# A change to a kernel

A Trainium2 kernel in raw Bass. Each change is traced through the code before it is run; then its result is given, and at the end why.

## The inputs

From the reference program:

~~~python
D_MODEL = 1024
BATCH = 1
SEQ = 512
DEPTH = 1
HEAD_DIM = 64
HEADS_PER_GROUP = 4
DILATION_GROUPS = ((128, 1), (512, 4), (2048, 16))
N_GROUPS = len(DILATION_GROUPS)
N_ATTN_HEADS = N_GROUPS * HEADS_PER_GROUP
ATTN_WIDTH = N_ATTN_HEADS * HEAD_DIM
ATTN_OUT_WIDTH = HEADS_PER_GROUP * HEAD_DIM
QUERY_BLOCK = 128
CONV_WIDTH = D_MODEL // 2
CONV_KERNEL = 31
N_BRANCHES = 2
SPLIT_POINTS = (ATTN_WIDTH, 2 * ATTN_WIDTH, 3 * ATTN_WIDTH, 3 * ATTN_WIDTH + 2 * CONV_WIDTH)
IN_COLS = 3 * ATTN_WIDTH + 2 * CONV_WIDTH + N_BRANCHES * D_MODEL
N_BUCKETS = 32
MAX_DISTANCE = 2048
N_EXPERTS = 16
N_EXPERT_GROUPS = 4
EXPERTS_PER_GROUP = N_EXPERTS // N_EXPERT_GROUPS
TOP_K = 2
D_FF_EXPERT = D_MODEL
MOE_BLOCK = 128
ALPHA = (2 * DEPTH) ** 0.25
BETA = (8 * DEPTH) ** -0.25
LN_EPS = 1e-5
kernel_name = "hybrid_dilated_attn_conformer_grouped_moe_deepnorm"
_drawn_inputs = setup_inputs
def setup_inputs(seed: int = 0) -> dict:
    key = jax.random.key(seed)
    ks = jax.random.split(key, 18)
    f32 = jnp.float32
    def nrm(k, shape, fan_in, scale=1.0):
        return jax.random.normal(k, shape, f32) * (scale * fan_in ** -0.5)
    def gain(k, shape):
        return 1.0 + 0.02 * jax.random.normal(k, shape, f32)
    def small(k, shape):
        return 0.02 * jax.random.normal(k, shape, f32)
    x = jax.random.normal(ks[0], (BATCH, SEQ, D_MODEL), f32)
    w_in = nrm(ks[1], (DEPTH, D_MODEL, IN_COLS), D_MODEL)
    w_in = w_in.at[..., 2 * ATTN_WIDTH:3 * ATTN_WIDTH].multiply(BETA)
    return {
        "x": x,
        "w_in": w_in,
        "w_attn_out": nrm(ks[2], (DEPTH, ATTN_OUT_WIDTH, D_MODEL), ATTN_OUT_WIDTH),
        "w_conv_out": nrm(ks[3], (DEPTH, CONV_WIDTH, D_MODEL), CONV_WIDTH),
        "w_o": nrm(ks[4], (DEPTH, D_MODEL, D_MODEL), D_MODEL, BETA),
        "conv_w": nrm(ks[5], (DEPTH, CONV_KERNEL, CONV_WIDTH), CONV_KERNEL),
        "conv_b": small(ks[6], (DEPTH, CONV_WIDTH)),
        "conv_ln_g": gain(ks[7], (DEPTH, CONV_WIDTH)),
        "conv_ln_b": small(ks[8], (DEPTH, CONV_WIDTH)),
        "ln_mix_g": gain(ks[9], (DEPTH, D_MODEL)),
        "ln_mix_b": small(ks[10], (DEPTH, D_MODEL)),
        "expert_w_gate_up": nrm(ks[11], (DEPTH, N_EXPERTS, D_MODEL, 2 * D_FF_EXPERT), D_MODEL, BETA),
        "expert_w_down": nrm(ks[12], (DEPTH, N_EXPERTS, D_FF_EXPERT, D_MODEL), D_FF_EXPERT, BETA),
        "ln_ffn_g": gain(ks[13], (DEPTH, D_MODEL)),
        "ln_ffn_b": small(ks[14], (DEPTH, D_MODEL)),
        "router_w": nrm(ks[15], (D_MODEL, N_EXPERTS), D_MODEL),
        "rel_bias": 0.5 * jax.random.normal(ks[16], (N_BUCKETS, N_ATTN_HEADS), f32),
    }
def setup_inputs(seed=0):
    import zlib
    import numpy as np
    out = dict(_drawn_inputs(seed))
    spreads = {}
    factors = {'conv_b': 6.404,
     'conv_ln_g': 25.363,
     'conv_ln_b': 64.631,
     'ln_ffn_g': 20.876,
     'ln_ffn_b': 21.752,
     'rel_bias': 20.761,
     'ln_mix_b': 2.702,
     'w_attn_out': 3.86}
    for name, (base, spread) in spreads.items():
        noise = np.random.default_rng([zlib.crc32(name.encode()), seed]).standard_normal(out[name].shape)
        drawn = base * np.exp(spread * noise) if base else spread * noise
        out[name] = __import__('jax').numpy.asarray(drawn.astype(out[name].dtype))
    for name, factor in factors.items():
        out[name] = (out[name] * factor).astype(out[name].dtype)
    return out
~~~

## The kernel

This version passes the check below. Parts that the changes do not touch are left out, as marked.

~~~python
from contextlib import ExitStack
import math
import numpy as np
import concourse.bass as bass
from concourse import mybir
F32 = mybir.dt.float32
F32R = mybir.dt.float32r
I32 = mybir.dt.int32
ALU = mybir.AluOpType
ACT = mybir.ActivationFunctionType
AX = mybir.AxisListType
P = 128
D = 1024
S = 512
NT = S // P
KT = D // P
HD = 64
NG = 3
DIL = (1, 4, 16)
HPG = 4
GW = HPG * HD
AW = NG * GW
CW = D // 2
CT = CW // P
TAPS = 31
NBUCKET = 32
MAXDIST = 2048
NE = 16
EG = 4
FF = D
IN_COLS = 3 * AW + 2 * CW + 2 * D
ALPHA = 2.0 ** 0.25
EPS = 1e-5
NEG = -1.0e30
GTW = 384
CH = 2048
CC = CH // KT
RM, HM = 3, 2
RE, HE = 12, 3
GU, DN = 8, 4
MAXBLK = 24
TAB = 32
def mixer_chunks():
    q0, k0, v0, u0, g0 = 0, AW, 2 * AW, 3 * AW, 3 * AW + 2 * CW
    out = []
    for half in range(2):
        out += [("in", u0 + half * CC), ("in", u0 + CW + half * CC)]
    for g in range(NG):
        out += [("in", q0 + g * GW), ("in", k0 + g * GW), ("in", v0 + g * GW)]
    out += [("in", g0 + D + c * CC) for c in range(4)]
    out += [("in", g0 + c * CC) for c in range(4)]
    out += [("conv", 0), ("conv", 1), ("attn", 0)]
    out += [("o", c) for c in range(4)]
    return out
CHUNKS = mixer_chunks()
NM = len(CHUNKS)
U_STEPS = range(0, 8)
QKV_STEPS = range(8, 26)
G1_STEPS = range(26, 34)
G0_STEPS = range(34, 42)
CONV_STEPS = range(42, 50)
ATTN_STEPS = range(50, 58)
UNITS = NG * NT
UNIT_STEP = [14 + u if u < 4 else 20 + u - 4 if u < 8 else 26 + u - 8 for u in range(UNITS)]
STEP_UNIT = {s: u for u, s in enumerate(UNIT_STEP)}
def chunk_of_step(s):
    if s < 42:
        return s // 2, s % 2 == 0, s % 2 == 1
    if s < 50:
        return 21 + (s - 42) // 4, (s - 42) % 4 == 0, (s - 42) % 4 == 3
    return 23, s == 50, s == 57
# ... lines 72 to 86 left out
CONV_PLAN = conv_plan()
STEP_END = [s for s in range(58) if chunk_of_step(s)[2]]
def tokens(row, g, i):
    return row[..., i * P:(i + 1) * P] if g == 0 else row[..., i::4]
def build(nc, x, w_in, w_attn_out, w_conv_out, w_o, conv_w, conv_b, conv_ln_g, conv_ln_b,
# ... lines 92 to 94 left out
    with ctx:
        base = (nc.sbuf_base + 63) // 64 * 64
        KB = 1024
        def at(name, shape, dt, kb):
            return nc.alloc_sbuf_tensor_at(name, shape, dt, offset=base + int(kb * KB)).ap()
        def sem(name):
            return ctx.enter_context(nc.semaphore(name))
# ... lines 102 to 130 left out
        RAW_KB = (32, 40, 48, 160, 176.5, 144, 152, 0, 8, 16, 24, 184.5)
# ... lines 132 to 147 left out
        def tiny(name, shape, dt=F32):
            n = int(np.prod(shape[1:])) * 4
            t = at(name, shape, dt, small[0])
            small[0] += (n + 31) // 32 * 32 / KB
            return t
# ... lines 153 to 180 left out
        sel = tiny("sel", [P, NT, NE])
        c4 = tiny("c4", [P, 8, NT])
        gwt = tiny("gwt", [P, 2, NT])
        vt = tiny("vt", [P, NE, NT, 3])
        cum = tiny("cum", [P, NT, NE])
# ... lines 186 to 201 left out
        ps = ctx.enter_context(nc.psum_tensor("ps", [P, 8, S], F32)).ap()
        gtab = nc.dram_tensor("gtab", [NG * HPG, P, GTW], F32).ap()
        x1d = nc.dram_tensor("x1d", [S, D], F32).ap()
        yd = nc.dram_tensor("yd", [2 * S, D], F32).ap()
# ... lines 206 to 236 left out
        xe_zero, ones_set, lnf_in = sem("xe_zero"), sem("ones_set"), sem("lnf_in")
        bv, idv, sel_blk, idx_mm, idx_ready, xe_in, xe_T, xeh_ready, xel_ready = (
            sem(n) for n in ("bv", "idv", "sel_blk", "idx_mm", "idx_ready", "xe_in", "xe_T", "xeh_ready", "xel_ready"))
        silu_done, he_ready, he_T, heh_ready, hel_ready, ye_ready, y_out = (
            sem(n) for n in ("silu_done", "he_ready", "he_T", "heh_ready", "hel_ready",
# ... lines 242 to 257 left out
        def mixer_source(n):
            kind, c = CHUNKS[n]
            if kind == "in":
                return win_v[:, :, c:c + CC]
            if kind == "conv":
                return wco_v[:, :, c * 512:(c + 1) * 512]
            if kind == "attn":
                return wao_v
            return wo_v[:, 2 * c:2 * c + 2, :]
        def mixer_shape(tile, n):
            kind, _ = CHUNKS[n]
            k = {"in": KT, "conv": CT, "attn": 2, "o": 2}[kind]
            return tile.rearrange("p (k c) -> p k c", k=k)
        M_USES = [len(range(s, NM, RM)) for s in range(RM)] + [0] * (RE - RM)
        def landed(b, q):
            return b * 16 + 16 * (M_USES[q % RE] + q // RE + 1)
        block = ctx.enter_context(nc.Block())
        @block.sync
        def _(sp):
            def fetch(q, src):
                dst = raw_e[q % RE]
                if len(src.shape) == 3:
                    dst = dst.rearrange("p (k c) -> p k c", k=2)
                sp.dma_start(dst, src).then_inc(raw_in[q % RE], 16)
            def load(b, q, src):
                sp.wait_ge(lo_ready, b * 12 + (NM + q - RE + 1))
                fetch(q, src)
            def block_chunks(b, cur, prev):
                for c in range(GU):
                    load(b, GU + c, expert(wgu_v, cur)[c])
                for c in range(DN):
                    load(b, 2 * GU + c, expert(wdn_v, prev)[c])
            def expert(v, e):
                return v[e] if isinstance(e, int) else v[bass.ds(e, 1)].rearrange(
                    "a c p n -> (a c) p n" if len(v.shape) == 4 else "a c p k n -> (a c) p k n")
# ... lines 293 to 313 left out
            for c in range(GU):
# ... lines 315 to 319 left out
                else:
                    load(0, GU + c, wgu_v[1, c])
            for c in range(DN):
                load(0, 2 * GU + c, wdn_v[0, c])
            with sp.Fori(2, NE) as i:
                block_chunks(i - 1, i, i - 1)
            sp.wait_ge(tables, 1)
            nblk = sp.value_load(eti[0:1, TAB - 1:TAB], min_val=0, max_val=MAXBLK - 1 - NE) + NE
            with sp.If(nblk > NE):
                with sp.Fori(NE, nblk) as i:
                    cur = sp.value_load(eti[0:1, bass.ds(i, 1)], min_val=0, max_val=NE - 1)
                    prev = sp.value_load(eti[0:1, bass.ds(i - 1, 1)], min_val=0, max_val=NE - 1)
                    block_chunks(i - 1, cur, prev)
            final = sp.value_load(eti[0:1, bass.ds(nblk - 1, 1)], min_val=0, max_val=NE - 1)
            for c in range(DN):
                load(nblk - 1, GU + c, expert(wdn_v, final)[c])
            sp.wait_ge(lo_ready, nblk * 12 + (NM - RE + 6 + 1))
            for j, v in enumerate((ln_ffn_g, ln_ffn_b)):
                sp.dma_start(lnf[:, j], bass.AP(v.tensor, 0, [[0, P], [1, D]])).then_inc(lnf_in, 16)
            sp.wait_ge(y_out, nblk * 16)
            for t in range(NT):
                sp.dma_start(yt[t], yd_v[t]).then_inc(yt_in[t], 16)
# ... lines 342 to 349 left out
        def _(pool):
# ... lines 351 to 369 left out
            pool.wait_ge(gt_out, 16 * NG)
            for a in range(2):
                pool.dma_start(bm[:, a], bass.AP(gtab.tensor, a * P * GTW + P - 1,
                                                     [[GTW - 1, P], [2 * P * GTW, 2], [1, 2 * P]])
                               ).then_inc(bm_in, 16)
                for g in (1, 2):
                    pool.dma_start(bm12[:, g - 1, a], bass.AP(gtab.tensor, (HPG * g + a) * P * GTW + 2 * P - 1,
                                                             [[GTW - 1, P], [2 * P * GTW, 2], [1, P]])).then_inc(bm_in, 16)
            pool.wait_ge(ln_in, 32)
            pool.wait_ge(m_ready, KT)
            pool.dma_start(x1, x_v).then_inc(xr_in, 16)
            for t in range(NT):
                if t < NT - 1:
                    pool.wait_ge(ln1_scaled, t + 1)
                    pool.tensor_tensor(x1[:, t], x1[:, t], lnm[:, 1], ALU.add).then_inc(x1_ready, 1)
                    pool.wait_ge(x1_ready, t + 1)
                else:
                    pool.wait_ge(x1_last, 1)
                pool.dma_start(x1d_v[t], x1[:, t]).then_inc(x1_out, 16)
            pool.wait_ge(x1_out, 16 * NT)
            pool.memset(xe, 0.0).then_inc(xe_zero, 1)
            def gather(i):
                pool.wait_ge(idx_ready, i + 1)
                pool.sem_inc(gathers_begun, 1)
                pool.indirect_dma_start(xe, None, x1d, bass.IndirectOffsetOnAxis(gidx[:, 0:1], 0),
                                        bounds_check=S - 1, oob_is_err=False).then_inc(xe_in, 16)
            def scatter(i):
                pool.wait_ge(sidx_ready, i + 1)
                pool.wait_ge(ye_ready, i + 1)
                pool.sem_inc(scatters_begun, 1)
                pool.indirect_dma_start(yd, bass.IndirectOffsetOnAxis(sidx[:, 0:1], 0), ye, None,
                                        bounds_check=2 * S - 1, oob_is_err=False).then_inc(y_out, 16)
            pool.wait_ge(xe_zero, 1)
            gather(0)
            for i in range(2):
                pool.wait_ge(xe_T, i + 1)
                gather(i + 1)
            pool.wait_ge(tables, 1)
            nblk = pool.value_load(eti[0:1, TAB - 1:TAB], min_val=0, max_val=MAXBLK - 1 - NE) + NE
            with pool.Fori(2, nblk) as i:
                scatter(i - 2)
                pool.wait_ge(xe_T, i + 1)
                gather(i + 1)
            for k in (2, 1):
                scatter(nblk - k)
            pool.wait_ge(residual, 1)
            pool.wait_ge(lnf_in, 32)
            for t in range(1, NT + 1):
                if t < NT:
                    pool.wait_ge(fin_w, t)
                    pool.tensor_tensor(ot[t], yt[t][:, 0], x1[:, t], ALU.add).then_inc(fin_a, 1)
                if t >= 2:
                    pool.wait_ge(fin_s, t - 1)
                    pool.tensor_tensor(ot[t - 2], ot[t - 2], lnf[:, 1], ALU.add).then_inc(fin_ready, 1)
        @block.tensor
        def _(pe):
            def three(dst, a, b, c, d, first, last):
                pe.matmul(dst, a, c, start=first, stop=False)
                pe.matmul(dst, a, d, start=False, stop=False)
                return pe.matmul(dst, b, c, start=False, stop=last)
            pe.wait_ge(sq_in, 16)
            for t in range(NT):
                pe.wait_ge(x_in[t], 16)
                for k in range(KT):
                    mm = pe.transpose(ps[:, k, t * P:(t + 1) * P], xt[:, t, k * P:(k + 1) * P], ident)
                    if t == NT - 1:
                        mm.then_inc(xT_done, 1)
            def scores(u):
                g, i = divmod(u, NT)
                w = 2 * P if g == 0 and i > 0 else P
                pe.wait_ge(proj_evac, 6 * g + 4)
                if u >= 1:
                    pe.wait_ge(s_add, u)
                if u == 0:
                    pe.wait_ge(glu_done, CT)
                for a in range(2):
                    for m in range(2):
                        q = qk[a * HD:(a + 1) * HD, g % 2, 0, m]
                        k = qk[a * HD:(a + 1) * HD, g % 2, 1, m]
                        keys = k[:, (i - 1) * P:(i + 1) * P] if w > P else tokens(k, g, i)
                        mm = pe.matmul(ps[:, 2 + a, m * w:(m + 1) * w], tokens(q, g, i), keys, start=True, stop=True)
                mm.then_inc(att_s, 1)
            def transpose_probs(u):
                g, i = divmod(u, NT)
                w = 2 * P if g == 0 and i > 0 else P
                pe.wait_ge(att_p, u + 1)
                if u >= 1:
                    pe.wait_ge(pt_evac, u)
                for kt in range(w // P):
                    for a in range(2):
                        for m in range(2):
                            mm = pe.transpose(ps[:, 4 + kt, (2 * a + m) * P:(2 * a + m + 1) * P],
                                              sc[:, u % 2, a, m, kt * P:(kt + 1) * P], ident)
                mm.then_inc(att_t, 1)
# ... lines 464 to 479 left out
            for s in range(58):
                if s == 2:
# ... lines 482 to 489 left out
                    for g in range(NG):
                        pe.wait_ge(xl_ready, 6 + g)
                        pe.matmul(ps[0:HPG, 5 + g, 0:GTW],
                                  relb[:, HPG * g:HPG * (g + 1)],
                                  btab[:, g], start=True, stop=True).then_inc(gt_mm, 1)
                if s in STEP_UNIT:
                    scores(STEP_UNIT[s])
# ... lines 497 to 521 left out
                if s == 41:
                    pe.wait_ge(mixv, 10)
                    pe.wait_ge(c_silu, CT)
                    for m in range(2):
                        for g in range(NG):
                            pe.matmul(ps[:, 2 + NG * m + g], spair[:, m], lsT[:, g], start=True, stop=True
                                      ).then_inc(mix_F, 1)
                n, first, last = chunk_of_step(s)
# ... lines 530 to 581 left out
            def transpose_x1(t):
                if t < NT - 1:
                    pe.wait_ge(x1_ready, t + 1)
                else:
                    pe.wait_ge(x1_last, 1)
                for k in range(KT):
                    mm = pe.transpose(ps[:, 2 * t + k // 4, k % 4 * P:(k % 4 + 1) * P],
                                      x1[:, t, k * P:(k + 1) * P], ident)
                mm.then_inc(x1_T, 1)
# ... lines 591 to 614 left out
            def router_logits(t):
                pe.wait_ge(x1T_sb, t + 1)
                for k in range(KT):
                    mm = pe.matmul(ps[:, 2 * t, 0:NE], x1T[t % 2][:, k * P:(k + 1) * P], rw[:, k],
                                   start=(k == 0), stop=(k == KT - 1))
                mm.then_inc(logits, 1)
# ... lines 621 to 629 left out
            selv = sel.rearrange("p t e -> p (t e)")
            pe.matmul(ps[:, 1, 0:NT * NE], upper, selv, start=True, stop=True)
            pe.matmul(ps[:, 3, 0:NT * NE], ones, selv, start=True, stop=True).then_inc(rank_mm, 1)
            def lookup(i):
                pe.wait_ge(sel_blk, i + 1)
                for t in range(NT):
                    mm = pe.matmul(ps[:, 7, 0:2], pe_sel[:, t], blk[:, t, 0:2], start=(t == 0), stop=(t == NT - 1))
                mm.then_inc(idx_mm, 1)
            def transpose_rows(i):
                pe.wait_ge(xe_in, 16 * i + 16)
                for k in range(KT):
                    mm = pe.transpose(ps[:, 6 + k // 4, k % 4 * P:(k % 4 + 1) * P], xe[:, k * P:(k + 1) * P], ident)
                mm.then_inc(xe_T, 1)
            def gate_up(i, b, q0):
                pe.wait_ge(xel_ready, i + 1)
                pe.wait_ge(xeh_ready, i + 1)
                if q0:
                    pe.wait_ge(he_ready, i)
                for c in range(GU):
                    q = q0 + c
                    h_, l_ = hi_e[q % HE], lo_e[q % HE]
                    pe.wait_ge(lo_ready, b * 12 + (NM + q + 1))
                    for n, (rows, cols) in enumerate(((xeh, h_), (xeh, l_), (xel, h_))):
                        for k in range(4):
                            mm = pe.matmul(ps[:, k], rows[:, c], cols[:, k * 512:(k + 1) * 512],
                                           start=(c == 0 and n == 0), stop=(c == GU - 1 and n == 2))
                    mm.then_inc(chunk_used, 1)
                    if c == 1:
                        if q0:
                            pe.wait_ge(hel_ready, i)
                            pe.wait_ge(heh_ready, i)
                        lookup(i + 1)
                transpose_rows(i + 1)
            def down(i, b, q0, prev):
                pe.wait_ge(heh_ready, i + 1)
                pe.wait_ge(hel_ready, i + 1)
                if prev:
                    pe.wait_ge(ye_ready, i)
                for c in range(DN):
                    q = q0 + c
                    h_, l_ = hi_e[q % HE], lo_e[q % HE]
                    pe.wait_ge(lo_ready, b * 12 + (NM + q + 1))
                    for k in range(2):
                        for n, (rows, cols) in enumerate(((heh, h_), (heh, l_), (hel, h_))):
                            for half in range(2):
                                mm = pe.matmul(ps[:, 4 + half], rows[:, 2 * c + k],
                                               cols[:, k * D + half * 512:k * D + (half + 1) * 512],
                                               start=(c + k + n == 0), stop=(c == DN - 1 and k == 1 and n == 2))
                    mm.then_inc(chunk_used, 1)
            def transpose_hidden(i):
                pe.wait_ge(he_ready, i + 1)
                pe.wait_ge(xel_ready, i + 2)
                pe.wait_ge(xeh_ready, i + 2)
                for k in range(KT):
                    mm = pe.transpose(ps[:, 6 + k // 4, k % 4 * P:(k % 4 + 1) * P], he[:, k * P:(k + 1) * P], ident)
                mm.then_inc(he_T, 1)
            lookup(0)
            transpose_rows(0)
            gate_up(0, 0, 0)
            transpose_hidden(0)
            gate_up(1, 0, GU)
            down(0, 0, 2 * GU, False)
            transpose_hidden(1)
            pe.wait_ge(tables, 1)
            nblk = pe.value_load(eti[0:1, TAB - 1:TAB], min_val=0, max_val=MAXBLK - 1 - NE) + NE
            with pe.Fori(2, nblk) as i:
                gate_up(i, i - 1, GU)
                down(i - 1, i - 1, 2 * GU, True)
                transpose_hidden(i)
            down(nblk - 1, nblk - 1, GU, True)
        @block.scalar
        def _(act):
            def cut(n):
                act.wait_ge(raw_in[n % RM], 16 * (n // RM + 1))
                if HM <= n < 24 + HM:
                    act.wait_ge(proj_done, STEP_END[n - HM] + 1)
                elif n >= HM:
                    act.wait_ge(wo_used, n - HM - 23)
                act.activation(hi_m[n % HM], raw_m[n % RM], ACT.Copy).then_inc(hi_ready, 1)
            def deviation(t, wait, n, done):
                act.wait_ge(wait, n)
                act.activation(sd[:, t], mv[:, t, 1:2], ACT.Sqrt, bias=cst[:, 36:37]).then_inc(done, 1)
            for k in range(KT):
                act.wait_ge(xT_done, k + 1)
                act.activation(xh[:, k], ps[:, k], ACT.Copy).then_inc(xh_ready, 1)
                if k == 4:
                    cut(0)
            def evacuate(s):
                act.wait_ge(proj_done, s + 1)
                if s in U_STEPS:
                    if s % 4 >= 2:
                        c = s // 4 * 2 + s % 4 - 2
                        if c >= 2:
                            act.wait_ge(glu_done, c - 1)
                        act.activation(glu[:, c % 2], ps[:, s], ACT.Sigmoid).then_inc(glu_sig, 1)
                elif s in QKV_STEPS:
                    g, r = divmod(s - 8, 6)
                    if g == 2 and r == 0:
                        act.wait_ge(att_s, NT)
                    if g == 2 and r == 4:
                        act.wait_ge(att_o, NT)
                    if r < 4:
                        act.activation(qk[:, g % 2, r // 2, r % 2], ps[:, s % 2], ACT.Copy,
# ... lines 733 to 742 left out
            def exponentials(u):
                g, i = divmod(u, NT)
                w = 2 * P if g == 0 and i > 0 else P
                act.wait_ge(s_max, u + 1)
                for a in range(2):
                    for m in range(2):
                        h = 2 * a + m
                        e = act.activation(sc[:, u % 2, a, m, 0:w], sc[:, u % 2, a, m, 0:w], ACT.Exp,
                                           bias=nmx[:, u, h:h + 1], accum_out=den[:, u, h:h + 1])
                e.then_inc(att_exp, 1)
            def probs_T(u):
                g, i = divmod(u, NT)
                w = 2 if g == 0 and i > 0 else 1
                act.wait_ge(att_t, u + 1)
                if u >= 1:
                    act.wait_ge(att_o, u)
                act.activation(pT[:, 0:w * S], ps[:, 4:4 + w].rearrange("p a c -> p (a c)"), ACT.Copy).then_inc(pt_evac, 1)
            def outputs_T(u):
                g, i = divmod(u, NT)
                act.wait_ge(att_o, u + 1)
                if u == 0:
                    act.wait_ge(cw_ready, 1)
                src = ps[:, 6, 0:2 * P].rearrange("p (m c) -> p m c", m=2)
                act.activation(tokens(oT[:, g], g, i), src, ACT.Copy).then_inc(o_evac, 1)
# ... lines 767 to 823 left out
            def cut_e(b, q):
                act.wait_ge(raw_in[q % RE], landed(b, q))
                if q >= HE:
                    act.wait_ge(chunk_used, b * 12 + (q - HE + 1))
                act.activation(hi_e[q % HE], raw_e[q % RE], ACT.Copy).then_inc(hi_ready, 1)
# ... lines 829 to 837 left out
                    if t >= 3:
                        act.wait_ge(logits, t - 2)
                    act.activation(x1T[(t - 1) % 2], ps[:, 2 * t - 2:2 * t].rearrange("p a c -> p (a c)"), ACT.Copy
                                   ).then_inc(x1T_sb, 1)
                if t == 3:
                    cut_e(0, 0)
            act.wait_ge(rv, 2)
            act.activation(pr, pr, ACT.Exp).then_inc(r_exp, 1)
            for m in range(1, HE):
                cut_e(0, m)
            def two_banks(bank):
                return ps[:, bank:bank + 2].rearrange("p a c -> p (a c)")
            def rows_hi(i):
                act.wait_ge(xe_T, i + 1)
                act.activation(xeh.rearrange("p k c -> p (k c)"), two_banks(6), ACT.Copy).then_inc(xeh_ready, 1)
            def hidden_hi(i):
                act.wait_ge(he_T, i + 1)
                act.activation(heh.rearrange("p k c -> p (k c)"), two_banks(6), ACT.Copy).then_inc(heh_ready, 1)
            def output(i, b, q):
                act.wait_ge(chunk_used, b * 12 + (q + 1))
                if not (isinstance(i, int) and i == 0):
                    act.wait_ge(y_out, i * 16)
                act.activation(ye, two_banks(4), ACT.Copy).then_inc(ye_ready, 1)
            def body(i, b, q0, n_chunks, skip=0, prev=True, prev2=True):
                for c in range(skip, n_chunks):
                    cut_e(b, q0 + c)
                    if c == (2 if n_chunks > DN else 0) and prev:
                        hidden_hi(i - 1)
                    if c == 2 and prev2:
                        output(i - 2, b, q0 - 1)
                    if c == min(GU + 2, n_chunks - 1) and n_chunks > DN:
                        act.wait_ge(chunk_used, b * 12 + (q0 + GU))
                        act.activation(he, two_banks(0), ACT.Silu).then_inc(silu_done, 1)
                        rows_hi(i + 1)
            rows_hi(0)
            body(0, 0, 0, GU, skip=HE, prev=False, prev2=False)
            body(1, 0, GU, GU + DN, prev2=False)
            act.wait_ge(tables, 1)
            nblk = act.value_load(eti[0:1, TAB - 1:TAB], min_val=0, max_val=MAXBLK - 1 - NE) + NE
            body(2, 1, GU, GU + DN)
            with act.Fori(3, nblk) as i:
                body(i, i - 1, GU, GU + DN)
            body(nblk, nblk - 1, GU, DN)
            output(nblk - 1, nblk - 1, GU + DN - 1)
            for t in range(NT):
                if t + 1 < NT:
                    act.wait_ge(yt_in[t + 1], 16)
                    act.activation(yt[t + 1][:, 0], yt[t + 1][:, 0], ACT.Copy, scale=gwt[:, 0, t + 1:t + 2]
                                   ).then_inc(fin_w, 1)
                deviation(t, fv, 4 * t + 4, fsd)
                if t + 1 < NT:
                    act.wait_ge(frstd, 3 * t + 3)
                    act.wait_ge(lgv, t + 1)
                    act.activation(ot[t], ot[t], ACT.Copy, scale=rstd[:, t]).then_inc(fin_s, 1)
        @block.vector
        def _(dve):
            def cut(n):
                dve.wait_ge(hi_ready, n + 1)
                dve.tensor_tensor(lo_m[n % HM], raw_m[n % RM], hi_m[n % HM].bitcast(F32), ALU.subtract).then_inc(lo_ready, 1)
            def inverse(t, root, done):
                r = rstd[:, t]
                dve.tensor_scalar(nw[:, t], mv[:, t, 1:2], EPS, None, ALU.add).then_inc(newton, 1)
                dve.wait_ge(root, t + 1)
                dve.reciprocal(r, sd[:, t]).then_inc(newton, 1)
                newton_at[0] += 2
                dve.wait_ge(newton, newton_at[0])
                dve.scalar_tensor_tensor(nw[:, t], nw[:, t], r, r, ALU.mult, ALU.mult).then_inc(done, 1)
                dve.wait_ge(done, 3 * t + 1)
                dve.tensor_scalar(nw[:, t], nw[:, t], -0.5, 1.5, ALU.mult, ALU.add).then_inc(done, 1)
                dve.wait_ge(done, 3 * t + 2)
                dve.tensor_tensor(r, r, nw[:, t], ALU.mult).then_inc(done, 1)
            newton_at = [0]
            conv_at = [0]
            def conv(ops):
                for j, k in ops:
                    t = conv_at[0]
                    w = cwt[:, j, k:k + 1]
                    src = hg[:, j, k:k + S]
                    if k == 0:
                        dve.wait_ge(glu_done, j + 1)
                        dve.wait_ge(cw_ready, 1)
                        dve.wait_ge(pad_zero, 1)
                        dve.tensor_scalar(cacc[:, j], src, w, cwt[:, j, TAPS:TAPS + 1], ALU.mult, ALU.add).then_inc(conv_op, 1)
                    else:
                        dve.wait_ge(conv_op, t - 1)
                        dve.scalar_tensor_tensor(cacc[:, j], src, w, cacc[:, j], ALU.mult, ALU.add).then_inc(conv_op, 1)
                    conv_at[0] += 1
            dve.memset(hg[:, :, 0:TAPS - 1], 0.0).then_inc(pad_zero, 1)
# ... lines 926 to 931 left out
            def add_bias(u):
# ... lines 933 to 943 left out
                dve.wait_ge(s_add, u + 1)
                dve.tensor_reduce(nmx[:, u].rearrange("p (a m) -> p a m", a=2), dst, AX.X, ALU.max, negate=True
                                  ).then_inc(s_max, 1)
            def normalise(u):
                g, i = divmod(u, NT)
                w = 2 * P if g == 0 and i > 0 else P
                dve.wait_ge(att_exp, u + 1)
                dve.reciprocal(rden[:, u], den[:, u]).then_inc(r_den, 1)
                dve.wait_ge(r_den, u + 1)
                v = sc[:, u % 2, :, :, 0:w]
                r = rden[:, u].rearrange("p (a m) -> p a m", a=2).unsqueeze(3).to_broadcast([P, 2, 2, w])
                dve.tensor_tensor(v, v, r, ALU.mult).then_inc(att_p, 1)
            mix_at = [0]
            def mix(ins):
                mix_at[0] += 1
                ins.then_inc(mixv, 1)
                dve.wait_ge(mixv, mix_at[0])
            def merge_lo(d):
                dve.wait_ge(m_hi, d + 1)
                dve.tensor_tensor(xl[:, d], sg1[:, d], xh[:, d].bitcast(F32), ALU.subtract).then_inc(m_ready, 1)
            for s in range(59):
                n, first, last = chunk_of_step(min(s, 57))
                if 1 <= s <= 8 and (s - 1) % 4 >= 2:
                    c = (s - 1) // 4 * 2 + (s - 1) % 4 - 2
                    dve.wait_ge(glu_sig, c + 1)
                    dve.tensor_tensor(hg[:, c, TAPS - 1:], ps[:, s - 3], glu[:, c % 2], ALU.mult).then_inc(glu_done, 1)
                if s in STEP_UNIT:
                    add_bias(STEP_UNIT[s])
# ... lines 972 to 987 left out
                if s == 35:
# ... lines 989 to 993 left out
                    for t in range(NT):
                        inverse(t, csd, crstd)
                        dve.wait_ge(crstd, 3 * t + 3)
                        dve.tensor_scalar(ctm[:, t], ps[:, 4 + t], mv[:, t, 0:1], rstd[:, t, 0:1], ALU.subtract, ALU.mult
                                          ).then_inc(cnorm, 1)
                if s == 37:
                    mix(dve.tensor_tensor(mxT, lsT[:, 0], lsT[:, 1], ALU.max))
                    mix(dve.tensor_tensor(mxT, mxT, lsT[:, 2], ALU.max))
                    mix(dve.tensor_tensor(lsT, lsT, mxT.unsqueeze(1).to_broadcast([HPG, NG, S]), ALU.subtract))
                    dve.wait_ge(mix_exp, 1)
                    mix(dve.tensor_tensor(mxT, lsT[:, 0], lsT[:, 1], ALU.add))
                    mix(dve.tensor_tensor(mxT, mxT, lsT[:, 2], ALU.add))
                    mix(dve.reciprocal(mxT, mxT))
                    mix(dve.tensor_tensor(lsT, lsT, mxT.unsqueeze(1).to_broadcast([HPG, NG, S]), ALU.mult))
                if s == 39:
                    for j in range(CT):
                        dve.wait_ge(c_hi, j + 1)
                        dve.tensor_tensor(cl[:, j], csil[:, j % 2], ch[:, j].bitcast(F32), ALU.subtract).then_inc(c_ready, 1)
                if s == 41:
                    for m in range(2):
                        for g in range(NG):
                            dve.wait_ge(mix_F, NG * m + g + 1)
                            dve.tensor_tensor(oT[:, g, m], oT[:, g, m], ps[:, 2 + NG * m + g], ALU.mult).then_inc(mixc, 1)
                        dve.wait_ge(mixc, 4 * m + 3)
                        dve.tensor_tensor(oT[:, 0, m], oT[:, 0, m], oT[:, 1, m], ALU.add).then_inc(mixc, 1)
# ... lines 1019 to 1023 left out
                if 43 <= s <= 50:
                    if s == 43:
                        dve.wait_ge(sig1, 1)
                    dve.wait_ge(proj_done, s)
                    dve.tensor_tensor(sg1[:, s - 43], sg1[:, s - 43], ps[:, (s - 1) % 2], ALU.mult).then_inc(mcv, 1)
                if s in (43, 47, 52):
                    cut(n + 1)
                if s >= 51:
# ... lines 1032 to 1034 left out
                    dve.wait_ge(proj_done, s)
                    dve.tensor_tensor(sg0[:, d], sg0[:, d], ps[:, d], ALU.mult).then_inc(mga, 1)
                    dve.wait_ge(mga, d + 1)
                    dve.wait_ge(mcv, d + 1)
# ... lines 1039 to 1046 left out
            def centre(t, rows, par, chain, done):
                dve.wait_ge(chain, 4 * t + 4)
                dve.scalar_tensor_tensor(rows, rows, mv[:, t, 0:1], par[:, 0], ALU.subtract, ALU.mult).then_inc(done, 1)
            def scale(t, rows, par, centred, inv, done):
                dve.wait_ge(centred, t + 1)
                dve.wait_ge(inv, 3 * t + 3)
                dve.scalar_tensor_tensor(rows, rows, rstd[:, t, 0:1], par[:, 1], ALU.mult, ALU.add).then_inc(done, 1)
            def moments(t, rows, chain, at):
                dve.wait_ge(chain, at)
                for h in range(2):
                    dve.bn_stats(stats[:, t, h], rows[:, h * 512:(h + 1) * 512]).then_inc(chain, 1)
                dve.wait_ge(chain, at + 2)
                dve.bn_aggr(mv[:, t], stats[:, t]).then_inc(chain, 1)
            dve.wait_ge(ln_in, 32)
            dve.wait_ge(xr_in, 16)
            for t in range(NT):
                dve.wait_ge(wo_done, t + 1)
                dve.scalar_tensor_tensor(x1[:, t], x1[:, t], ALPHA,
                                         ps[:, 2 * t:2 * t + 2].rearrange("p a c -> p (a c)"),
                                         ALU.mult, ALU.add).then_inc(lnv, 1)
                moments(t, x1[:, t], lnv, 4 * t + 1)
                centre(t, x1[:, t], lnm, lnv, gv)
                inverse(t, lsd, lrstd)
            scale(NT - 1, x1[:, NT - 1], lnm, gv, lrstd, x1_last)
            def cut_e(b, q):
                dve.wait_ge(hi_ready, b * 12 + (NM + q + 1))
                dve.tensor_tensor(lo_e[q % HE], raw_e[q % RE], hi_e[q % HE].bitcast(F32), ALU.subtract).then_inc(lo_ready, 1)
            cut_e(0, 0)
            rv_at = [0]
            def link(ins):
                rv_at[0] += 1
                ins.then_inc(rv, 1)
                dve.wait_ge(rv, rv_at[0])
            def over_e(v):
                return v.unsqueeze(2).to_broadcast([P, NT, NE])
            dve.wait_ge(small_in, 80)
            dve.wait_ge(logits, NT)
            lgp = ps[:, 0:8, 0:NE].rearrange("p (t a) e -> p t a e", a=2)[:, :, 0]
            link(dve.tensor_reduce(c4[:, 0], lgp, AX.X, ALU.max))
            link(dve.tensor_tensor(pr, lgp, over_e(c4[:, 0]), ALU.subtract))
            dve.wait_ge(r_exp, 1)
            link(dve.tensor_reduce(c4[:, 1], pr, AX.X, ALU.add))
            link(dve.reciprocal(c4[:, 1], c4[:, 1]))
            link(dve.tensor_tensor(pr, pr, over_e(c4[:, 1]), ALU.mult))
            p4 = pr.rearrange("p t (g e) -> p (t g) e", e=4)
            link(dve.tensor_tensor(s6[:, :, 0:3], p4[:, :, 0:3], p4[:, :, 1:4], ALU.add))
            link(dve.tensor_tensor(s6[:, :, 3:5], p4[:, :, 0:2], p4[:, :, 2:4], ALU.add))
            link(dve.tensor_tensor(s6[:, :, 5:6], p4[:, :, 0:1], p4[:, :, 3:4], ALU.add))
            link(dve.tensor_reduce(gsc.rearrange("p t g -> p (t g)"), s6, AX.X, ALU.max))
            def first_best(out_, vals, best, cand, n, ids, row):
                bc = lambda v: v.unsqueeze(2).to_broadcast([P, NT, n])
                link(dve.tensor_reduce(c4[:, row], vals, AX.X, ALU.max))
                link(dve.tensor_tensor(cand, vals, bc(c4[:, row]), ALU.is_ge))
                link(dve.scalar_tensor_tensor(cand, cand, -100.0, ids.unsqueeze(1).to_broadcast([P, NT, n]),
                                              ALU.mult, ALU.add))
                link(dve.tensor_reduce(c4[:, best], cand, AX.X, ALU.min))
                link(dve.tensor_tensor(out_, cand, bc(c4[:, best]), ALU.is_equal))
            ids16, ids4 = cst[:, 0:16], cst[:, 24:28]
            first_best(ohg, gsc, 3, gcd, EG, ids4, 2)
            og = ohg.rearrange("p t g -> p (t g)").unsqueeze(2).to_broadcast([P, NT * EG, 4])
            v16 = lambda v: v.rearrange("p t (g e) -> p (t g) e", e=4)
            link(dve.tensor_tensor(v16(t16a), p4, og, ALU.mult))
            link(dve.tensor_tensor(v16(t16a), v16(t16a), og, ALU.add))
            link(dve.tensor_scalar(t16a, t16a, -1.0, None, ALU.add))
            first_best(oh1, t16a, 3, t16b, NE, ids16, 4)
            link(dve.scalar_tensor_tensor(t16a, oh1, -4.0, t16a, ALU.mult, ALU.add))
            first_best(oh2, t16a, 3, t16b, NE, ids16, 5)
            link(dve.tensor_tensor(c4[:, 6], c4[:, 4], c4[:, 5], ALU.add))
            link(dve.reciprocal(c4[:, 6], c4[:, 6]))
            link(dve.tensor_tensor(gwt, c4[:, 4:6], c4[:, 6:7].to_broadcast([P, 2, NT]), ALU.mult))
            link(dve.tensor_tensor(sel, oh1, oh2, ALU.add))
            dve.engine_nop().then_inc(sel_ready, 1)
            vte = vt.rearrange("p e t c -> p t e c")
            link(dve.tensor_copy(vte[:, :, :, 0], cst[:, 16:20].unsqueeze(2).to_broadcast([P, NT, NE])))
            link(dve.tensor_tensor(vte[:, :, :, 1], oh2, cst[:, 20:24].unsqueeze(2).to_broadcast([P, NT, NE]), ALU.add))
            dve.wait_ge(rank_mm, 1)
            in_tile = ps[:, 3, 0:NT * NE].rearrange("p (t e) -> p t e", t=NT)
            link(dve.tensor_copy(cum, in_tile))
            for t in range(1, NT):
                link(dve.tensor_tensor(cum[:, t], cum[:, t], cum[:, t - 1], ALU.add))
            link(dve.tensor_tensor(t16a, ps[:, 1, 0:NT * NE].rearrange("p (t e) -> p t e", t=NT), cum, ALU.add))
            link(dve.tensor_tensor(t16a, t16a, in_tile, ALU.subtract))
            link(dve.scalar_tensor_tensor(t16a, t16a, 1.0, sel, ALU.add, ALU.mult))
            link(dve.tensor_scalar(vte[:, :, :, 2], t16a, -1.0, None, ALU.add))
            link(dve.memset(bbase, 0.0))
            def block_table():
                cnt = cum[:, NT - 1]
                link(dve.tensor_scalar(xtr, cnt, float(P), None, ALU.is_gt))
                for b in (2, 3):
                    link(dve.scalar_tensor_tensor(xtr, cnt, float(b * P), xtr, ALU.is_gt, ALU.add))
                link(dve.tensor_copy(cs[:, 0], xtr))
                src = 0
                for sh in (1, 2, 4, 8):
                    link(dve.tensor_copy(cs[:, 1 - src, 0:sh], cs[:, src, 0:sh]))
                    link(dve.tensor_tensor(cs[:, 1 - src, sh:], cs[:, src, sh:], cs[:, src, :NE - sh], ALU.add))
                    src = 1 - src
                link(dve.tensor_tensor(cs[:, 1 - src], cs[:, src], xtr, ALU.subtract))
                ends, starts = cs[:, src], cs[:, 1 - src]
                js = cst[:, 28:36].unsqueeze(2).to_broadcast([P, 8, NE])
                row = lambda v: v.unsqueeze(1).to_broadcast([P, 8, NE])
                link(dve.tensor_tensor(ov, js, row(ends), ALU.is_lt))
                link(dve.tensor_tensor(ov2, js, row(starts), ALU.is_ge))
                link(dve.tensor_tensor(ov, ov, ov2, ALU.mult))
                link(dve.tensor_tensor(ov2, js, row(starts), ALU.subtract))
                link(dve.scalar_tensor_tensor(ov2, ov2, 1.0, ov, ALU.add, ALU.mult))
                link(dve.memset(etf, 0.0))
                link(dve.tensor_reduce(bbase[:, NE:NE + 8], ov2, AX.X, ALU.add))
                link(dve.tensor_scalar(bbase[:, NE:NE + 8], bbase[:, NE:NE + 8], float(P), None, ALU.mult))
                link(dve.tensor_tensor(ov, ov, row(ids16), ALU.mult))
                link(dve.tensor_reduce(etf[:, NE:NE + 8], ov, AX.X, ALU.add))
                link(dve.tensor_copy(etf[:, 0:NE], ids16))
                link(dve.tensor_copy(etf[:, TAB - 1:TAB], ends[:, NE - 1:NE]))
                dve.tensor_copy(eti, etf).then_inc(tables, 1)
            bv_at = [0]
            def select(i, static):
                if static:
                    e = i
                else:
                    e = dve.value_load(eti[0:1, bass.ds(i, 1)], min_val=0, max_val=NE - 1)
                dve.tensor_copy(blk, vt[:, bass.ds(e, 1)].rearrange("p a t c -> p (a t) c")).then_inc(bv, 1)
                dve.wait_ge(bv, i * 2 + 1)
                dve.tensor_scalar(blk[:, :, 2], blk[:, :, 2], bbase[:, bass.ds(i, 1)], None, ALU.subtract).then_inc(bv, 1)
                dve.wait_ge(bv, i * 2 + 2)
                for t in range(NT):
                    ins = dve.tensor_scalar(pe_sel[:, t], iota, blk[:, t, 2:3], None, ALU.is_equal)
                ins.then_inc(sel_blk, 1)
            def indices(i):
                dve.wait_ge(idx_mm, i + 1)
                dve.tensor_copy(idf, ps[:, 7, 0:2]).then_inc(idv, 1)
                dve.wait_ge(idv, i * 3 + 1)
                dve.tensor_scalar(idz, idf, 0.0, 8192.0, ALU.is_equal, ALU.mult).then_inc(idv, 1)
                dve.wait_ge(idv, i * 3 + 2)
                dve.scalar_tensor_tensor(idf, idf, -1.0, idz, ALU.add, ALU.add).then_inc(idv, 1)
                dve.wait_ge(idv, i * 3 + 3)
                dve.tensor_copy(orow[:, bass.ds(i, 1)], idf[:, 1:2])
                dve.tensor_copy(gidx, idf[:, 0:1]).then_inc(idx_ready, 1)
                dve.wait_ge(idx_ready, i + 1)
            def output_rows(i):
                if not (isinstance(i, int) and i == 0):
                    dve.wait_ge(y_out, i * 16)
                dve.tensor_copy(sidx, orow[:, bass.ds(i, 1)]).then_inc(sidx_ready, 1)
            def rows_lo(i):
                dve.wait_ge(xeh_ready, i + 1)
                dve.tensor_tensor(xel.rearrange("p k c -> p (k c)"), ps[:, 6:8].rearrange("p a c -> p (a c)"),
                                  xeh.bitcast(F32).rearrange("p k c -> p (k c)"), ALU.subtract).then_inc(xel_ready, 1)
            def hidden_lo(i):
                dve.wait_ge(heh_ready, i + 1)
                dve.tensor_tensor(hel.rearrange("p k c -> p (k c)"), ps[:, 6:8].rearrange("p a c -> p (a c)"),
                                  heh.bitcast(F32).rearrange("p k c -> p (k c)"), ALU.subtract).then_inc(hel_ready, 1)
            def body(i, b, q0, n_chunks, skip=0, prev=True, prev2=True):
                for c in range(skip, n_chunks):
                    cut_e(b, q0 + c)
                    if n_chunks > DN and c == max(1, skip):
                        select(i + 1, isinstance(i, int))
                    if c == (2 if n_chunks > DN else 0) and prev:
                        hidden_lo(i - 1)
                    if c == 2 and prev2:
                        output_rows(i - 2)
                    if n_chunks > DN and c == 4:
                        indices(i + 1)
                    if c == min(GU + 2, n_chunks - 1) and n_chunks > DN:
                        dve.wait_ge(silu_done, i + 1)
                        dve.tensor_tensor(he, he, ps[:, 2:4].rearrange("p a c -> p (a c)"), ALU.mult).then_inc(he_ready, 1)
                        rows_lo(i + 1)
            select(0, True)
            indices(0)
            for m in range(1, HE):
                cut_e(0, m)
            rows_lo(0)
            block_table()
            body(0, 0, 0, GU, skip=HE, prev=False, prev2=False)
            body(1, 0, GU, GU + DN, prev2=False)
            body(2, 1, GU, GU + DN)
            dve.wait_ge(tables, 1)
            nblk = dve.value_load(eti[0:1, TAB - 1:TAB], min_val=0, max_val=MAXBLK - 1 - NE) + NE
            with dve.Fori(3, nblk) as i:
                body(i, i - 1, GU, GU + DN)
            body(nblk, nblk - 1, GU, DN)
            output_rows(nblk - 1)
            dve.wait_ge(x1_out, 16 * NT)
            dve.tensor_scalar(x1, x1, ALPHA, None, ALU.mult).then_inc(residual, 1)
            dve.wait_ge(residual, 1)
            dve.wait_ge(lnf_in, 32)
            for t in range(NT):
                o = ot[t]
                dve.wait_ge(yt_in[t], 16)
                if t == 0:
                    dve.scalar_tensor_tensor(o, yt[t][:, 0], gwt[:, 0, t:t + 1], x1[:, t], ALU.mult, ALU.add
                                             ).then_inc(fin_0, 1)
                    dve.wait_ge(fin_0, 1)
                else:
                    dve.wait_ge(fin_a, t)
                dve.scalar_tensor_tensor(o, yt[t][:, 1], gwt[:, 1, t:t + 1], o, ALU.mult, ALU.add).then_inc(fv, 1)
                moments(t, o, fv, 4 * t + 1)
                centre(t, o, lnf, fv, lgv)
                inverse(t, fsd, frstd)
            scale(NT - 1, ot[NT - 1], lnf, lgv, frstd, fin_last)
def bucket(dist):
    exact = NBUCKET // 2
    if dist < exact:
        return dist
    v = np.log(np.float32(dist) / np.float32(exact)) / np.float32(math.log(MAXDIST / exact)) * np.float32(NBUCKET - exact)
    return min(exact + int(v), NBUCKET - 1)
def constants():
    sq = np.zeros((5, P, P), np.float32)
    sq[0] = np.eye(P)
    sq[1] = np.triu(np.ones((P, P)), 1)
    sq[2] = np.arange(P)
    sq[3, :, 0:16] = np.arange(16)
    tok = np.arange(NT)[None, :] * P + np.arange(P)[:, None]
    sq[3, :, 16:20] = tok + 1
# ... lines 1258 to 1279 left out
_INS = ["x", "w_in", "w_attn_out", "w_conv_out", "w_o", "conv_w", "conv_b", "conv_ln_g", "conv_ln_b",
        "ln_mix_g", "ln_mix_b", "expert_w_gate_up", "expert_w_down", "ln_ffn_g", "ln_ffn_b", "router_w", "rel_bias"]
def kernel(**inputs):
    import concourse.bacc as bacc
    from concourse.bass_utils import run_bass_kernel_spmd
    nc = bacc.Bacc("TRN2", target_bir_lowering=False, num_devices=1)
    sq, tb = constants()
    arrays, args = {}, []
    for name, a in [(n, inputs[n]) for n in _INS] + [("c_square", sq), ("c_bucket", tb)]:
        a = np.ascontiguousarray(a)
        arrays[f"in_{name}"] = a
        args.append(nc.dram_tensor(f"in_{name}", a.shape, mybir.dt.from_np(a.dtype), kind="ExternalInput").ap())
    args.append(nc.dram_tensor("out_0", (1, S, D), F32, kind="ExternalOutput").ap())
# ... lines 1293 to 1296 left out
~~~

## The check

Each version is built for the chip and then run in the instruction-level simulator with its race detector on. The run must end, and the outputs must be finite and agree with the reference within bounds. A version can fail by a data race, a semaphore race, a deadlock, NaN or inf, wrong values, a read of memory that it has not written, or a refusal by the build. The simulator fills memory that was never written with NaN and refuses most reads of bytes that still belong to an earlier tile. The race detector takes semaphore waits and drains, with what follows from them, as order. Queue order serves between TensorE's matmuls and transposes, except in the row-tile case below; on another engine it does not order a compute instruction's write after an earlier compute instruction's read, whatever the distance. It also counts as data races, when nothing orders them, two engines on one PSUM bank and 32-partition quadrant, reads included; two matmuls from different row tiles of one tiling mode into one bank and quadrant; and two Pool instructions in which different Q7 cores both read or both write the same 16 partitions, the cores being counted from each operand's start partition. A wait on an engine's compute instruction covers its earlier compute instructions. Most reads of SBUF or PSUM bytes last written under another tensor's name are refused, padding included.

## Change 1, to the kernel above

~~~diff
--- before.py
+++ after.py
@@ -404,9 +404,12 @@
             for i in range(2):
                 pool.wait_ge(xe_T, i + 1)
                 gather(i + 1)
+            scatter(0)
+            pool.wait_ge(xe_T, 3)
+            gather(3)
             pool.wait_ge(tables, 1)
             nblk = pool.value_load(eti[0:1, TAB - 1:TAB], min_val=0, max_val=MAXBLK - 1 - NE) + NE
-            with pool.Fori(2, nblk) as i:
+            with pool.Fori(3, nblk) as i:
                 scatter(i - 2)
                 pool.wait_ge(xe_T, i + 1)
                 gather(i + 1)
@@ -690,9 +693,12 @@
             gate_up(1, 0, GU)
             down(0, 0, 2 * GU, False)
             transpose_hidden(1)
+            gate_up(2, 1, GU)
+            down(1, 1, 2 * GU, True)
+            transpose_hidden(2)
             pe.wait_ge(tables, 1)
             nblk = pe.value_load(eti[0:1, TAB - 1:TAB], min_val=0, max_val=MAXBLK - 1 - NE) + NE
-            with pe.Fori(2, nblk) as i:
+            with pe.Fori(3, nblk) as i:
                 gate_up(i, i - 1, GU)
                 down(i - 1, i - 1, 2 * GU, True)
                 transpose_hidden(i)
@@ -872,9 +878,9 @@
             rows_hi(0)
             body(0, 0, 0, GU, skip=HE, prev=False, prev2=False)
             body(1, 0, GU, GU + DN, prev2=False)
+            body(2, 1, GU, GU + DN)
             act.wait_ge(tables, 1)
             nblk = act.value_load(eti[0:1, TAB - 1:TAB], min_val=0, max_val=MAXBLK - 1 - NE) + NE
-            body(2, 1, GU, GU + DN)
             with act.Fori(3, nblk) as i:
                 body(i, i - 1, GU, GU + DN)
             body(nblk, nblk - 1, GU, DN)
@@ -1111,9 +1117,6 @@
             first_best(oh1, t16a, 3, t16b, NE, ids16, 4)
             link(dve.scalar_tensor_tensor(t16a, oh1, -4.0, t16a, ALU.mult, ALU.add))
             first_best(oh2, t16a, 3, t16b, NE, ids16, 5)
-            link(dve.tensor_tensor(c4[:, 6], c4[:, 4], c4[:, 5], ALU.add))
-            link(dve.reciprocal(c4[:, 6], c4[:, 6]))
-            link(dve.tensor_tensor(gwt, c4[:, 4:6], c4[:, 6:7].to_broadcast([P, 2, NT]), ALU.mult))
             link(dve.tensor_tensor(sel, oh1, oh2, ALU.add))
             dve.engine_nop().then_inc(sel_ready, 1)
             vte = vt.rearrange("p e t c -> p t e c")
@@ -1129,6 +1132,10 @@
             link(dve.scalar_tensor_tensor(t16a, t16a, 1.0, sel, ALU.add, ALU.mult))
             link(dve.tensor_scalar(vte[:, :, :, 2], t16a, -1.0, None, ALU.add))
             link(dve.memset(bbase, 0.0))
+            def gate_weights():
+                link(dve.tensor_tensor(c4[:, 6], c4[:, 4], c4[:, 5], ALU.add))
+                link(dve.reciprocal(c4[:, 6], c4[:, 6]))
+                link(dve.tensor_tensor(gwt, c4[:, 4:6], c4[:, 6:7].to_broadcast([P, 2, NT]), ALU.mult))
             def block_table():
                 cnt = cum[:, NT - 1]
                 link(dve.tensor_scalar(xtr, cnt, float(P), None, ALU.is_gt))
@@ -1210,13 +1217,14 @@
                         rows_lo(i + 1)
             select(0, True)
             indices(0)
+            gate_weights()
             for m in range(1, HE):
                 cut_e(0, m)
             rows_lo(0)
-            block_table()
             body(0, 0, 0, GU, skip=HE, prev=False, prev2=False)
             body(1, 0, GU, GU + DN, prev2=False)
             body(2, 1, GU, GU + DN)
+            block_table()
             dve.wait_ge(tables, 1)
             nblk = dve.value_load(eti[0:1, TAB - 1:TAB], min_val=0, max_val=MAXBLK - 1 - NE) + NE
             with dve.Fori(3, nblk) as i:
~~~

### Trace

1. The diff, hunk by hunk.
- Pool: `scatter(0)`, `pool.wait_ge(xe_T, 3)` and `gather(3)` go before the `tables` wait, and the loop starts at 3. Touched: `xe`, `gidx`, `sidx`, `ye`, `yd`, and the semaphores `idx_ready`, `xe_in`, `sidx_ready`, `ye_ready`, `y_out`.
- PE: `gate_up(2, 1, GU)`, `down(1, 1, 2 * GU, True)` and `transpose_hidden(2)` go before the `tables` wait, and the loop starts at 3. Banks 0-7.
- ACT: `body(2, 1, GU, GU + DN)` moves before the `tables` wait and the load of `nblk`.
- DVE: three gate-weight links leave the router chain (`c4` rows 4-6, `gwt`, `rv`).
- DVE: they return as `gate_weights()`, defined there.
- DVE: `gate_weights()` is called after `indices(0)`, and `block_table()` goes from before `body(0)` to after `body(2)`. Touched: `xtr`, `cs`, `ov`, `ov2`, `etf`, `bbase`, `eti`, `tables`.

2. Pool trip counts. The old loop at i=2 ran `scatter(0)`, `xe_T` 3, `gather(3)`, which is exactly the peeled code. The new first trip i=3 runs `scatter(1)`, `xe_T` 4, `gather(4)`. A middle trip i=9 runs `scatter(7)`, `gather(10)`. The last, i=nblk-1, runs `scatter(nblk-3)` and `gather(nblk)`; the tail scatters nblk-2 and nblk-1. Each index occurs once. nblk is at least 16, so a start of 3 is always below the bound.

3. PE trip counts. The old i=2 trip called `gate_up(2, 1, GU)`, `down(1, 1, 16, True)`, `transpose_hidden(2)`. The peeled calls match it in every argument. The loop from 3 to nblk-1 and the final `down(nblk - 1, ...)` are consistent. `chunk_used` after gate_up(0), gate_up(1), down(0) is 8+8+4 = 20, then 28 after gate_up(2) and 32 after down(1).

4. Can anything needed before `tables` still be waiting for `tables`? This is the main deadlock question, because DVE now increments it only after `body(2)`. Take DVE's `body(2, 1, 8, 12)`.
- c=0: `cut_e(1, 8)` needs `hi_ready`, from ACT's `cut_e(1, 8)`, which needs raw chunk 8 and `chunk_used` 12+6 = 18. PE reaches 20 in down(0).
- The raw chunk comes from SP's `with sp.Fori(2, NE)` at i=2, `block_chunks(1, 2, 1)`. SP's `tables` wait stands after that loop, so SP supplies it with only `lo_ready` waits.
- c=1: `select(3)` is static, since i=2 is a Python integer; no `eti` read.
- c=2: `hidden_lo(1)` needs `heh_ready` 2, from ACT `hidden_hi(1)`, from PE `transpose_hidden(1)`, all ahead of `tables`. `output_rows(0)` skips its wait and raises `sidx_ready` to 1.
- c=4: `indices(3)` needs `idx_mm` 4, from `lookup(3)` inside PE's peeled `gate_up(2)`.

5. Rest of that trip. At c=10 ACT needs `chunk_used` 12+16 = 28, reached by gate_up(2) alone. It raises `silu_done` to 3, and then `rows_hi(3)` needs `xe_T` 4. PE's `transpose_rows(3)` needs `xe_in` 64, that is, `gather(3)`. Pool gives it without `tables`, provided `scatter(0)` clears: `sidx_ready` 1 from step 4, and `ye_ready` 1 from ACT's `output(0, 1, 7)`, which waits `chunk_used` 12+8 = 20. That is met after down(0). `gather(3)` itself needs `xe_T` 3 (transpose_rows(2), in gate_up(1)) and `idx_ready` 4 (step 4).
At c=11, `cut_e(1, 19)` needs 12+17 = 29, the first chunk of down(1). Down(1) needs `heh_ready` 2, `hel_ready` 2 and `ye_ready` 1, all given. So DVE finishes `body(2)`, runs `block_table()`, and every waiting engine is released.

6. Could ACT be caught? Its `body(2)` ends with `cut_e(1, 19)` and only then waits for `tables`. PE's `transpose_hidden(2)` needs `he_ready` 3, `xel_ready` 4 and `xeh_ready` 4; all are raised at c=10 on DVE and ACT. No cycle.

7. Did the removed early `tables` waits order any bytes? For `xe`: gather(3) overwrites what transpose_rows(2) read, and `xe_T` 3 covers that. For `gidx`: DVE writes it in indices(3) after `idx_mm` 4, from lookup(3), which PE issues after waiting `xe_in` 48; gather(2) has completed. For `sidx`: output_rows(1) waits `y_out` 16. For `ye`: output(1) waits `y_out` 16. The Trainium skill's DMA page says the full increment of 16 means all data landed, so these thresholds are real completion waits.

8. Does any reader meet tables before they exist? `eti` is read by SP, PE, ACT, Pool and DVE by `value_load`, each after `wait_ge(tables, 1)`. `bbase[:, ds(i, 1)]` for i=0..3 is read before `block_table()`, and `link(dve.memset(bbase, 0.0))` precedes `select(0)`; `block_table` writes only columns 16-23. Those columns are first read by `select(16)` in the dynamic loop, after `tables`. Every step except the last inside `block_table` is a `link`, and the last increments `tables`, so DVE's own read is also ordered.

9. Moved reads in `block_table`: `cum[:, NT - 1]` and `cst`. `cum` is a `tiny` allocation with no other printed writer. `cst[:, 36:37]` is used by ACT in the last normalisation, so `cst` lives on. Declarations of `xtr`, `cs`, `ov`, `ov2`, `etf` are left out; whether they overlap `he`, `heh`, `hel` or `ye`, which are now written before the table is formed, cannot be seen. Nothing printed shows such an overlap.

10. `gate_weights()`. It reads `c4` rows 4 and 5, written by linked reductions with `first_best(oh1, ..., 4)` and `(oh2, ..., 5)`; nothing between rewrites them. Rows 0-3 are separate. The `sel` link depends on `oh1` and `oh2`, not on `gwt`, so `sel_ready` stays valid. The shifted `rv` count matters only to a reader with a larger threshold; the printed one outside `link`, which counts its own waits, is `act.wait_ge(rv, 2)`, unaffected, as the first two links stay put. `gwt` is read by ACT at the end: DVE's increment of `tables` comes later than its write, and ACT waits for that.

11. PSUM. `block_table` and `gate_weights` touch no bank. PE, ACT and DVE keep their order per bank in block 2: banks 0-1 read after `chunk_used` 28, rewritten after `he_ready`; banks 4-5 copied by output(0) and rewritten in down(1) after `ye_ready` 1; bank 7's lookup(3) follows `hel_ready` 2 and `heh_ready` 2, and transpose_rows(3) waits `xe_in` 64, which follows `idx_ready` 4 and hence DVE's read of bank 7.

12. Weighing. The peel is made alike on Pool, PE, ACT and DVE, and SP needs none. The riskiest new access is `gather(3)` before `tables`, closed by `pool.wait_ge(xe_T, 3)` and `idx_ready` 4; the deadlock risk is closed by `scatter(0)` depending only on ACT's and DVE's `body(2)`, both ahead of `tables`. What remains is an unseen overlap of the table's scratch. The forecast is a pass.

Verdict before the run: it passes the check (chance of passing: 86 in 100).

### Result

The version passed the check.

## Why change 1 passed

A near version deadlocked:

~~~text
DeadlockException: Deadlock detected!
simulate(): machine quiescent with 52 timeline(s) still parked — deadlock:
  core 0 I-3091: parked on SemWait { wait: SyncWait { sync_type: semaphore, id: 113, ant_name: Some("lo_ready"), wait_mode: sem_ge_imm, wait_value: Some(49), wait_reg: None }, receive_overhead_ns: 29 }
  core 0 I-3109: parked on Device
~~~

From that version to this one:

~~~diff
--- before.py
+++ after.py
@@ -879,7 +879,7 @@
             body(0, 0, 0, GU, skip=HE, prev=False, prev2=False)
             body(1, 0, GU, GU + DN, prev2=False)
+            body(2, 1, GU, GU + DN)
             act.wait_ge(tables, 1)
             nblk = act.value_load(eti[0:1, TAB - 1:TAB], min_val=0, max_val=MAXBLK - 1 - NE) + NE
-            body(2, 1, GU, GU + DN)
             with act.Fori(3, nblk) as i:
                 body(i, i - 1, GU, GU + DN)
~~~

The riskiest place is the scalar engine's order around `tables`. `block_table()` now runs only after DVE's `body(2, 1, GU, GU + DN)`, so every engine that supplies that trip must issue its share of it ahead of its own wait for `tables`. DVE's first `cut_e(1, 8)` waits for `hi_ready` 12+28+8+1 = 49, and only ACT's matching `cut_e(1, 8)` raises it. ACT's `body(2, 1, GU, GU + DN)` ahead of `act.wait_ge(tables, 1)` supplies it. Pool and PE have trip 2 peeled ahead of their own waits, and SP reaches its `tables` wait only after `with sp.Fori(2, NE)`.

The near version kept ACT's `body(2)` after the wait. ACT then needs `tables`, which DVE raises after a trip that needs ACT. `lo_ready` stops at 28 mixer cuts plus 20 expert cuts, 48.

The value 49 fits two places: PE's `gate_up(2, 1, GU)` at q=8 (12+28+8+1), and SP's load for b=2, q=8 (24+28+8-12+1). The message does not name the engine; both starve from the same cycle. The deciding rule comes from the code's semaphore waits: no engine may wait for `tables` before work that the engine raising it still needs.

The trace in hindsight. Steps 4 to 6 decided it: they follow DVE's trip 2 to ACT, PE, Pool and SP and show each supplier ahead of its `tables` wait. The recounts hold: `chunk_used` 18, 20, 28, 29 and 32; `xe_in` 48 and 64. Step 6 saw that ACT's moved `body(2)` precedes the wait, but did not spell out that leaving it behind closes the cycle. Step 9 left open whether the table's scratch shares bytes with `he`, `heh`, `hel` or `ye`, whose declarations are left out; the pass settles that doubt for the simulator only, and a chip was not run.

To carry over. When the increment that releases several engines is moved behind a loop trip, check that every engine supplying that trip runs its share before its own wait on that semaphore.
